# A change to a kernel

A Trainium2 kernel in raw Bass. Each change is traced through the code before it is run; then its result is given, and at the end why.

## The inputs

From the reference program:

~~~python
D_MODEL = 1024
BATCH = 1
SEQ = 1024
DEPTH = 2
DEC_BATCH = 1
DEC_SEQ = 64
PAST_LEN = 1024
CHUNK = 64
D_MIX = D_MODEL
A_WIDTH = D_MIX // 2
A_BLOCKS = 8
A_BLOCK_W = A_WIDTH // A_BLOCKS
CONV_W = 4
LRU_C = 8.0
B_HEAD_DIM = 64
B_WIDTH = D_MIX // 4
B_HEADS = B_WIDTH // B_HEAD_DIM
IDX_HEADS = 8
IDX_DIM = 32
TOPK_MAX = 256
C_HALF = 32
C_HEAD_DIM = 2 * C_HALF
C_WIDTH = D_MIX // 4
C_HEADS = C_WIDTH // C_HEAD_DIM
Q_BLOCK = 128
EPS = 1e-6
IN_SIZES = (A_WIDTH, A_WIDTH, B_WIDTH, B_WIDTH, B_WIDTH, B_WIDTH, IDX_HEADS * IDX_DIM, IDX_DIM, IDX_HEADS,
            C_WIDTH, C_WIDTH, C_WIDTH, C_WIDTH)
D_IN = sum(IN_SIZES)
kernel_name = 'hybrid_rglru_dsa_diffattn_stream_step'
~~~

The reference program's inputs, by name, type and shape:

~~~text
x_prompt: float32 [1, 1024, 1024]
x_sample: float32 [1, 64, 1024]
cache_a_conv: float32 [2, 1, 3, 512]
state_a_h: float32 [2, 1, 512]
cache_b_k: float32 [2, 1, 1024, 4, 64]
cache_b_v: float32 [2, 1, 1024, 4, 64]
cache_b_kidx: float32 [2, 1, 1024, 32]
cache_c_k: float32 [2, 1, 1024, 4, 64]
cache_c_v: float32 [2, 1, 1024, 4, 64]
norm_pre: float32 [2, 1024]
norm_post: float32 [2, 1024]
w_in: float32 [2, 1024, 3368]
w_out: float32 [2, 1024, 1024]
a_conv_w: float32 [2, 4, 512]
a_conv_b: float32 [2, 512]
a_rg_w: float32 [2, 8, 64, 64]
a_rg_b: float32 [2, 512]
a_in_w: float32 [2, 8, 64, 64]
a_in_b: float32 [2, 512]
a_lambda: float32 [2, 512]
c_lam_q1: float32 [2, 32]
c_lam_k1: float32 [2, 32]
c_lam_q2: float32 [2, 32]
c_lam_k2: float32 [2, 32]
c_subln: float32 [2, 64]
~~~

## The kernel

This version passes the check below. Parts that the changes do not touch are left out, as marked.

~~~python
import concourse.bass as bass
from concourse import mybir
from contextlib import ExitStack
DEPTH = 2
P = 128
DM = 1024
KT = DM // P
NPR, NSA = 1024, 64
N = NPR + NSA
NT = 9
SAMPLE = NT - 1
PAST = 1024
AW = 512
AJ = AW // P
# ... lines 15 to 26 left out
UW = 256
# ... lines 28 to 31 left out
RING = 2
# ... lines 33 to 35 left out
def rows(t):
    return P if t < SAMPLE else NSA
def width(t):
    return P * (t + 1) if t < SAMPLE else PAST + NSA
# ... lines 40 to 50 left out
SCORED = [t for t in range(NT) if width(t) > TOPK]
SC0, _at = {}, 0
for _t in SCORED:
    SC0[_t] = _at
    _at += width(_t)
SCW = _at
IXW = SCW // 2 + N
ORDER = [7, SAMPLE, 6, 0, 1, 2, 3, 4, 5]
BITS = 31
SPLITS = [6, 2, BITS - 8]
SHARED = 10
ACT_TILES = [6, 7, SAMPLE]
DVE_TILES = [t for t in SCORED if t not in ACT_TILES]
# ... lines 64 to 76 stand in the diff
ATT = [(t, kind, h) for t in ORDER for kind in "CB" for h in range(units_of(t, kind))]
NTH = [ORDER.index(t) for t, _, _ in ATT]
FIRST = [NTH.index(n) for n in range(NT)] + [len(ATT)]
FIRST_B = [FIRST[n] + 4 for n in range(NT)]
def maps_of(i):
    t, kind, _ = ATT[i]
    return 2 if kind == "C" and t != SAMPLE else 1
def last_map(n, kind):
    i = (FIRST_B[n] if kind == "C" else FIRST[n + 1]) - 1
    return ("qk", i, maps_of(i) - 1)
def proj_steps(t):
    return KT if t == SAMPLE else 2 * KT
# ... lines 89 to 92 left out
def schedule():
    units = ATT
    steps = []
    waiting = []
    finish = []
    hold = [FIRST[ORDER.index(SAMPLE) + 1] + FIRST_PROJ]
    begun = [0]
    def scores(i):
# ... lines 101 to 103 left out
        return [[("qk", i, m)] + ([("qk2", i, m)] if units[i][0] == SAMPLE else []) + [("exp", i, m)]
                for m in range(maps_of(i))]
    def take(i, most):
        new = []
        while waiting and most and i >= hold[0]:
            n, q = waiting.pop(0)
            new.append(("proj", n, q))
            most -= 1
            if q == proj_steps(ORDER[n]) - 1:
                new.append(("square", n))
                late = 2 if mix_place(n + 1) == mix_place(n) else 1
                finish.append((i + 1, n))
                if late == 2:
                    hold[0] = i + 2
        return new
    steps += sum(scores(0), []) + LAST_ROWS
    for i, (t, kind, h) in enumerate(units):
        nk = -(-width(t) // P)
        groups = [("tr", i, g) for g in range(-(-nk // 4))]
        rows_now = [("rows", finish.pop(0)[1])] if finish and finish[0][0] <= i else []
        quota = QUOTA.get(t, 0)
        pv = [("pv", i - 1)] if i else []
        div = [("div", i - 1)] if i else []
        n = NTH[i]
        ytr = []
        if i - FIRST[n] == YTR + 1 and n:
            ytr = [("ytr", n - 1)]
            waiting += [(n - 1, q) for q in range(proj_steps(ORDER[n - 1]))]
        nxt = scores(i + 1)
        one, two = (nxt + [[], []])[:2]
        own = [("comb", i)]
# ... lines 135 to 165 stand in the diff
    steps += new + [("rows", NT - 1)]
    return steps
def front():
    def mm(u, s, p):
        return [("mm", u, s, p, k) for k in range(KT)]
    steps = [("xt", 0), ("xt", 1), ("xt", 2)] + mm("iq", 0, 0) + [("xt", 3)] + mm("iq", 1, 0)
    steps += [("xt", 4), ("xt", 5)] + mm("iq", 0, 1) + [("xt", 6), ("xt", 7), ("xt", 8)] + mm("iq", 1, 1)
    steps += mm("iq", 0, 2) + mm("iq", 1, 2)
    for p in range(2):
        steps += mm("ik", 0, p)
# ... lines 176 to 184 left out
    steps += todo[:KT]
    todo = todo[KT:]
    steps += [("iw",), ("iqs", SCORED[0], 0), ("iqs", SCORED[0], 1)]
    credit = 0.0
    for t in SCORED:
        w = min(width(t), PAST)
        for h in range(HI):
            steps.append(("ix", t, h))
            credit += 0.25 + w / 960 - w / 2400
            if h in (3, 5) and t != SCORED[-1]:
                steps.append(("iqs", SCORED[SCORED.index(t) + 1], h // 4))
            while credit > 0.64 and todo:
                steps.append(todo.pop(0))
                credit -= 0.64
    steps.append(("ixr",))
    todo += [k for u in UNITS[6:10] for s in range(2) for p in range(3) for k in mm(u, s, p)]
    done = 0
    for k in todo:
        steps.append(k)
        if k[4] < KT - 1:
            continue
        done += 1
        steps += after_piece(done)
    for n, (u, g) in enumerate([(u, g) for u in UNITS[10:] for g in range(len(TMG))]):
        if ("tm", u, g) in LAST_ROWS:
            continue
        steps.append(("tm", u, g))
        steps += [("count", b) for b, at in enumerate(COUNTS_AT) if at == n]
    return steps
# ... lines 214 to 218 left out
PAD_C_AT = [FIRST_B[n] if ORDER[n] != SAMPLE else FIRST[n] + 1 for n in range(NT - 1)] + [None]
MAPS = [s for s in STEPS if s[0] == "qk"]
# ... lines 221 to 223 left out
XJOB = {k: n for n, k in enumerate([s for s in FRONT if s[0] in ("xt", "iw", "iqs", "ix", "ixr")])}
# ... lines 225 to 227 left out
TJOB = {k: n for n, k in enumerate([s for s in STEPS if s[0] in ("tr", "ytr")])}
COMBINED = [0 if maps_of(i) == 1 else sum(maps_of(k) == 2 for k in range(i + 1)) for i in range(len(ATT))]
def groups_of(i):
    return -(-(-(-width(ATT[i][0]) // P)) // 4)
def build(nc, x0, w_in, acst, gate_w, npost, w_out, ckT, kidxT, vcache,
# ... lines 233 to 238 left out
    with ctx:
# ... lines 240 to 251 left out
        r_xn, at_xn = region("r_xn", KT * N)
        r_qk, at_qk = region("r_qk", 8 * N)
        r_vg, at_vg = region("r_vg", NT * DM)
        r_ax, at_ax = region("r_ax", AJ * AXW)
        r_ag, at_ag = region("r_ag", AJ * N)
        r_ix, at_ix = region("r_ix", IXW)
        r_sc, at_sc = region("r_sc", SCW + 64)
        r_w, at_w = region("r_w", RING * KT * UW + 320)
# ... lines 260 to 266 left out
        chunk = sb("chunk", P, bf16)
# ... lines 268 to 271 left out
        sm = sb("sm", 256)
        smi = sb("smi", 32, i32)
        xnT = r_xn[:, :].rearrange("p (k n) -> p k n", k=KT)
        kTc = r_xn[:, 0:4 * PAST].rearrange("p (c n) -> p c n", c=4)
        vc = r_xn[:, 4 * PAST:8 * PAST].rearrange("p (k n) -> p k n", k=8)
        wo = r_xn[:, 0:KT * DM].rearrange("p (k n) -> p k n", k=KT)
        qk = r_qk[:, :].rearrange("p (c n) -> p c n", c=8)
# ... lines 279 to 281 left out
        xt = [r_vg[:, t * DM:(t + 1) * DM] for t in range(NT)]
        xsq = r_qk[:, 4 * N:4 * N + DM]
        rl = [r_vg[:, b * N:(b + 1) * N] for b in range(2)]
        ac = [r_vg[:, j * ACW:(j + 1) * ACW] for j in range(AJ)]
        tw = [r_vg[:, (AJ + j) * ACW:(AJ + j + 1) * ACW] for j in range(AJ)]
        tall = r_vg[:, AJ * ACW:2 * AJ * ACW]
        ax = [r_ax[:, j * AXW:(j + 1) * AXW] for j in range(AJ)]
# ... lines 289 to 291 left out
        ag = r_ag[:, :].rearrange("p (j n) -> p j n", j=AJ)
# ... lines 293 to 305 left out
        qb = [rounded("qb_" + b, 4 * P, at)[:, :].rearrange("p (g c n) -> p g c n", g=2, c=2)
              for b, at in (("hi", at_xn + 4 * KT * DM), ("lo", at_w + 4 * 3904))]
# ... lines 308 to 315 left out
        unsel = {t: ixh[:, SC0[t]:SC0[t] + width(t)] for t in SCORED}
        eqs = ixh[:, SCW:SCW + N]
        eqn = r_ix[:, :].bitcast(u16)[:, SCW + N:SCW + 2 * N]
        sc = {t: r_sc[:, SC0[t]:SC0[t] + width(t)] for t in SCORED}
        ex = [r_sc[:, b * N:(b + 1) * N] for b in range(4)]
        ring = [r_w[:, b * KT * UW:(b + 1) * KT * UW].rearrange("p (k n) -> p k n", k=KT) for b in range(RING)]
# ... lines 322 to 326 left out
        wg = r_res[:, :].rearrange("p (j g n) -> p j g n", j=AJ, g=2)
        res = r_res
        res2, gpost2 = (a[:, :].rearrange("p (s b) -> p s b", s=2) for a in (r_res, gpost))
        ssx, rsx = sm[:, 0:NT], sm[:, 16:16 + NT]
        iw = sm[:, 32:32 + NT * HI].rearrange("p (t h) -> p t h", t=NT)
        cnt, need = sm[:, 104:111], sm[:, 112:119]
        sp4, nsp8 = sm[:, 124:128], sm[:, 220:224]
        spt = sm[:, 128:144].rearrange("p (a j) -> p a j", a=4)
        lams = sm[:, 144:148]
        nlam = sm[:, 148:149]
        negm = sm[:, 152:156]
        den = sm[:, 156:160]
        rden = sm[:, 160:164]
        mixc = sm[:, 164:166]
        msc, rsc = sm[:, 168:172], sm[:, 172:176]
        sso, rso, sso2 = sm[:, 176:178], sm[:, 178:180], sm[:, 180:181]
        hl = sm[:, 184:192].rearrange("p (j g) -> p j g", j=AJ)
        cvl = sm[:, 192:216].rearrange("p (j g c) -> p j g c", j=AJ, g=2)
        lamp = sm[:, 216:217]
        v, smask, cb, kb = smi[:, 0:7], smi[:, 7:14], smi[:, 14:21], smi[:, 21:28]
        bits = sb("bits", 32, i32)
        limit, kbf, maskf = sm[:, 224:231], sm[:, 231:238], sm[:, 238:241]
        sti, maski = sm[:, 241:256].bitcast(i32), smi[:, 28:31]
# ... lines 350 to 358 left out
        def sem(name):
            s = ctx.enter_context(nc.semaphore(name))
            SEMS.append(s)
            return s
# ... lines 363 to 371 left out
        x_in = [sem("x_in%d" % t) for t in range(NT)]
        cst_in, wg_zero, wg_in = sem("cst_in"), sem("wg_zero"), sem("wg_in")
        w_ready = [sem("w_ready0"), sem("w_ready1")]
# ... lines 375 to 393 left out
        hl_ready = sem("hl_ready")
        sel_ready = sem("sel_ready")
        cand_ready, act_counted = sem("cand_ready"), sem("act_counted")
        lam_s, lam_e, lam_ready = sem("lam_s"), sem("lam_e"), sem("lam_ready")
        negm_ready, comb_ready = sem("negm_ready"), sem("comb_ready")
        yh_ready, y_ready = sem("yh_ready"), sem("y_ready")
        yT_ready = sem("yT_ready")
        sso_ready, rso_ready, res_ready = sem("sso_ready"), sem("rso_ready"), sem("res_ready")
        xres_in, half_out = sem("xres_in"), sem("half_out")
        cst_next, w_next = sem("cst_next"), sem("w_next")
        end_filled, end_scaled, end_ready = sem("end_filled"), sem("end_scaled"), sem("end_ready")
        carry_sso, carry_rso, carry_mix = sem("carry_sso"), sem("carry_rso"), sem("carry_mix")
        carry_res, carry_stored = sem("carry_res"), sem("carry_stored")
        kc_in, wo_in, gpost_in = sem("kc_in"), sem("wo_in"), sem("gpost_in")
        stored, y_stored, ik_stored = sem("stored"), sem("y_stored"), sem("ik_stored")
        setup = ctx.enter_context(nc.semaphore("setup"))
        bits_made = ctx.enter_context(nc.semaphore("bits_made"))
        diag_made = ctx.enter_context(nc.semaphore("diag_made"))
# ... lines 412 to 425 stand in the diff
                    ins = nc.vector.memset(sm[:, 224 + b:225 + b], float(2 ** (BITS - 1 - b)))
                ins.then_inc(bits_made, 1)
                dve.wait_ge(bits_made, 1)
                nc.vector.tensor_copy(bits[:, 0:BITS], sm[:, 224:224 + BITS]).then_inc(bits_made, 1)
                dve.wait_ge(setup, 4)
                idr = r_xn[:, 0:P]
                nc.vector.tensor_copy(idr, ident[:, :]).then_inc(setup, 1)
                dve.wait_ge(setup, 5)
                fold = r_xn[:, P:P + DI]
                nc.vector.tensor_tensor(fold, idr[:, 0:DI], idr[:, DI:2 * DI], ALU.add).then_inc(setup, 1)
                dve.wait_ge(setup, 6)
                nc.vector.tensor_tensor(fold, fold, idr[:, 2 * DI:3 * DI], ALU.add).then_inc(setup, 1)
                dve.wait_ge(setup, 7)
                nc.vector.tensor_tensor(fold, fold, idr[:, 3 * DI:4 * DI], ALU.add).then_inc(setup, 1)
                dve.wait_ge(setup, 8)
                for n, m in enumerate((selh, sell)):
                    nc.vector.memset(m[:, :].bitcast(f32), 0.0).then_inc(setup, 1)
                    dve.wait_ge(setup, 9 + 3 * n)
                    for g in (n, n + 2):
                        nc.vector.tensor_copy(m[:, DI * g:DI * (g + 1)], fold).then_inc(setup, 1)
            @block.gpsimd
            def _(pool):
                nc.gpsimd.memset(ident[:, :], 0.0).then_inc(setup, 1)
                nc.gpsimd.memset(diagm[:, :], 0.0).then_inc(setup, 1)
                nc.gpsimd.memset(mhalf[:, :], -0.5)
                nc.gpsimd.memset(chunk[:, :], 0.0).then_inc(setup, 1)
                pool.wait_ge(setup, 3)
                nc.gpsimd.memset(chunk[0:64, 64:128], 1.0)
                nc.gpsimd.affine_select(out=ident[:, :], in_=ident[:, :], compare_op=ALU.not_equal, fill=1.0,
                                        base=0, pattern=[[-1, P]], channel_multiplier=1).then_inc(setup, 1)
                nc.gpsimd.affine_select(out=diagm[:, :], in_=diagm[:, :], compare_op=ALU.not_equal, fill=MASKED,
                                        base=0, pattern=[[-1, P]], channel_multiplier=1).then_inc(diag_made, 1)
                nc.gpsimd.memset(diag2[:, :], 0.0).then_inc(diag_made, 1)
                pool.wait_ge(diag_made, 2)
                for h in range(2):
                    nc.gpsimd.tensor_copy(diag2[0:NSA, NSA * h:NSA * (h + 1)], diagm[0:NSA, 0:NSA])
        def on_slot(key, w=3 * BANK, r=P):
            slot = slot_ap[SLOT[key] % 2][0:r, :]
            if ATT[key[1]][0] != SAMPLE and SLOT[key] % 2:
                slot = slot[:, BANK:] if width(ATT[key[1]][0]) > BANK else ps[0:r, BANK:2 * BANK]
            return slot[:, 0:min(w, slot.shape[1])]
        def wait_filled(eng, key):
            n = SLOT[key]
            eng.wait_ge(filled[n % 2], n // 2 + 1)
# ... lines 470 to 509 left out
        def evac_pT(eng, copy, i, g):
            r, w = P, width(ATT[i][0])
# ... lines 512 to 522 left out
        def combine(dve, link, i, f):
            t, kind, h = ATT[i]
            r, w = P, width(t)
            vec = nc.vector
            for m in range(maps_of(i)):
                wait_drained(dve, ("qk", i, m))
            d = [den[0:r, (f + m) % 4:(f + m) % 4 + 1] for m in range(2)]
            rr = [rden[0:r, 2 * (i % 2) + m:2 * (i % 2) + m + 1] for m in range(2)]
            if kind == "B":
                link(vec.reciprocal(rr[0], d[0]))
                return
            if t == SAMPLE:
                link(vec.reciprocal(rr[0], d[0]))
# ... lines 536 to 547 stand in the diff
            vec = nc.vector
            dve.wait_ge(o_filled, i + 1)
            if n >= 2 and kind == "C" and h == 0:
                dve.wait_ge(t_filled, TJOB[("ytr", n - 2)] + 1)
            if kind == "C" and h == 0 and n >= 1:
                dve.wait_ge(y_ready, 2 * n - 1)
            col = (BW if kind == "C" else 0) + DC * h * (4 // units_of(t, kind))
            yy = yt[n % 2][0:r, col:col + DC]
            rr = rden[:, 2 * (i % 2):2 * (i % 2) + 1]
            if t < SAMPLE:
                vec.tensor_scalar(yy, obank[:, 0:DC], rr, None, ALU.mult).then_inc(o_drained, 1)
            elif kind == "C":
                link(vec.tensor_scalar(ysq[NSA:P, :], obank[NSA:P, 0:DC], rr[NSA:P, :], None, ALU.mult))
                link(vec.tensor_copy(ysq[0:NSA, :], ysq[NSA:P, :]))
                vec.scalar_tensor_tensor(yy, obank[0:NSA, 0:DC], rr[0:NSA, :], ysq[0:NSA, :], ALU.mult,
                                         ALU.add).then_inc(o_drained, 1)
            else:
                link(vec.tensor_scalar(ysq[NSA:P, :], obank[NSA:P, DC:2 * DC], rr[NSA:P, :], None, ALU.mult))
                link(vec.tensor_copy(yt[n % 2][0:NSA, col + DC:col + 2 * DC], ysq[NSA:P, :]))
                vec.tensor_scalar(yy, obank[0:NSA, 0:DC], rr[0:NSA, :], None, ALU.mult).then_inc(o_drained, 1)
# ... lines 568 to 571 left out
        for layer in range(DEPTH):
            x_from = y if layer else x0
            has_prev, has_next = layer > 0, layer + 1 < DEPTH
            base = 1 if has_prev else NT
            ended = None if has_next else ("rows", NT - 1)
            deferred = [("square", NT - 1), ("rows", NT - 1)] if has_next else []
            with nc.Block() as block:
                @block.sync
                def _(sp):
                    def load_next(t):
                        r0 = P * t
                        sp.dma_start(xt[t][0:rows(t), :], y[r0:r0 + rows(t), :]).then_inc(x_in[t], 16)
                    def load_unit(u):
                        if u >= RING:
                            wait_ring_filled(sp, UNIT_END[UNITS[u - RING]])
                        sp.dma_start(ring[u % RING], w_in[layer, u]).then_inc(w_ready[u % RING], 16)
                    if has_prev:
                        load_unit(1)
# ... lines 590 to 595 stand in the diff
                    for half in range(2):
                        hp = slice(64 * half, 64 * half + 64)
                        sp.dma_start(wg[hp, :, :, 64 * half:64 * half + 64], gate_w[layer, half])\
                          .then_inc(wg_in, 16)
                    load_unit(2)
                    sp.wait_ge(ikf_ready, 1)
                    sp.dma_start(o_ik[layer], ikf[0:DI, :]).then_inc(ik_stored, 16)
                    def keys_out(u):
                        for n, (uu, s, p) in enumerate(KPIECES):
                            if uu != u:
# ... lines 606 to 609 left out
                            sp.dma_start(o_k[layer, :, (2 if u == "ck" else 0) + s, c0:c0 + cn], kraw_st[b][:, 0:cn])\
# ... lines 611 to 633 left out
                    for u in range(3, len(UNITS)):
                        load_unit(u)
# ... lines 636 to 642 left out
                    sp.dma_start(kTc, ckT[layer]).then_inc(kc_in, 16)
                    sp.dma_start(vc, vcache[layer]).then_inc(kc_in, 16)
                    sp.wait_ge(cvl_done, AJ)
                    sp.dma_start(o_conv[layer], sm[:, 192:216]).then_inc(stored, 16)
                    sp.wait_ge(hl_ready, 1)
                    sp.dma_start(o_h[layer], sm[:, 184:192]).then_inc(stored, 16)
                    tokens_ready(sp)
                    for n, c in enumerate((0, 2)):
                        sp.dma_start(o_v[layer, n, 0:NPR].rearrange("(t p) n -> p t n", p=P),
                                     vg[:, 0:SAMPLE, c * BW:(c + 1) * BW]).then_inc(stored, 16)
                        sp.dma_start(o_v[layer, n, NPR:N], vg[0:NSA, SAMPLE, c * BW:(c + 1) * BW]).then_inc(stored, 16)
                    last = max(i for i, (t, _, _) in enumerate(ATT) if t == SAMPLE)
                    def finish(n):
                        t = ORDER[n]
                        r, r0 = rows(t), P * t
                        if n >= 1:
                            sp.wait_ge(res_ready, n)
                        sp.dma_start(xres[0:r, :], x_from[r0:r0 + r, :]).then_inc(xres_in, 16)
                    def store(n):
                        t = ORDER[n]
                        r, r0 = rows(t), P * t
                        sp.wait_ge(res_ready, n + 1)
                        sp.dma_start(y[r0:r0 + r, :], res[0:r, :]).then_inc(y_stored, 16)
                    if has_prev:
                        sp.wait_ge(carry_stored, 16)
                    sp.wait_ge(sel_ready, len(SCORED))
                    sp.dma_start(gpost, npost[layer]).then_inc(gpost_in, 16)
                    finish(0)
                    for s in STEPS:
                        if s[0] == "qk" and s[2] == 0:
                            n = NTH[s[1]]
                            if s[1] == PAD_C_AT[n] and n + 1 in STACKED:
# ... lines 675 to 683 stand in the diff
                                sp.wait_ge(res_ready, NT)
                                sp.dma_start(y[r0:r0 + P, 0:BANK], res[:, 0:BANK]).then_inc(y_stored, 16)
                                sp.wait_ge(end_ready, 1)
                                sp.dma_start(y[r0:r0 + P, BANK:DM], res[:, BANK:DM]).then_inc(y_stored, 16)
                                continue
                            store(s[1])
                            if s[1] + 1 < NT:
                                finish(s[1] + 1)
                        elif s == ("pv", len(ATT) - 1) and has_next:
                            sp.wait_ge(o_filled, len(ATT))
# ... lines 694 to 696 left out
                            sp.dma_start(ring[0], w_in[layer + 1, 0]).then_inc(w_next, 16)
                            sp.dma_start(cst[:, :], acst[layer + 1]).then_inc(cst_next, 16)
                            for t in EARLY_X[1]:
                                load_next(t)
                    if has_next:
# ... lines 702 to 704 left out
                    sp.wait_ge(y_stored, 16 * (NT - len(deferred) // 2 + (0 if has_next else 1)))
                    sp.wait_ge(stored, 16 * 6)
                    sp.wait_ge(ik_stored, 16)
                @block.gpsimd
                def _(pool):
                    steps = [0]
                    def link(ins):
                        steps[0] += 1
                        ins.then_inc(pool_step, 1)
                        pool.wait_ge(pool_step, steps[0])
# ... lines 715 to 740 left out
                    for j in range(AJ):
# ... lines 742 to 744 left out
                    for j in range(AJ):
# ... lines 746 to 752 left out
                    pool.wait_ge(gx_done, AJ)
                    pool.wait_ge(root_ready, 1)
                    for j in range(AJ):
                        nc.gpsimd.tensor_tensor(ac[j], ac[j], tw[j], ALU.mult).then_inc(u_ready, 1)
                    for j in range(AJ):
# ... lines 758 to 765 left out
                    pool.wait_ge(ya_ready, AJ)
# ... lines 767 to 792 left out
                    def pad_c(n):
                        t, r = ORDER[n], rows(ORDER[n])
                        cols = slice(P * t, P * t + r)
                        if t == SAMPLE:
                            wait_filled(pool, last_map(n - 1, "C"))
                            for g in range(4):
                                rg = slice(CHALF * g, CHALF * (g + 1))
                                ins = nc.gpsimd.tensor_copy(qsc[rg, g // 2, :, g % 2, :],
                                                            qk[rg, QK0["cq"]:QK0["cq"] + 2, cols])
# ... lines 802 to 810 left out
                        for g in range(4):
                            rg = slice(CHALF * g, CHALF * (g + 1))
                            nc.gpsimd.tensor_copy(qc[0][rg, g // 2, g % 2, :, 0:r],
                                                  qk[rg, QK0["cq"]:QK0["cq"] + 2, cols]).then_inc(qc_hi, 1)
                            pool.wait_ge(qc_hi, 4 * len(before) + g + 1)
                        for g in range(4):
                            rg = slice(CHALF * g, CHALF * (g + 1))
                            nc.gpsimd.tensor_tensor(qc[1][rg, g // 2, g % 2, :, 0:r],
                                                    qk[rg, QK0["cq"]:QK0["cq"] + 2, cols],
# ... lines 820 to 822 left out
                    def pad_b(n):
                        t, r = ORDER[n], rows(ORDER[n])
                        cols = slice(P * t, P * t + r)
                        if t == SAMPLE:
                            wait_filled(pool, last_map(n - 1, "B"))
                            for g in range(2):
                                rg = slice(DB * g, DB * (g + 1))
                                ins = nc.gpsimd.tensor_copy(qsb[rg, :, g, :], qk[rg, QK0["bq"]:QK0["bq"] + 2, cols])
# ... lines 831 to 839 left out
                        for g in range(2):
                            rg = slice(DB * g, DB * (g + 1))
                            nc.gpsimd.tensor_copy(qb[0][rg, g, :, 0:r],
                                                  qk[rg, QK0["bq"]:QK0["bq"] + 2, cols]).then_inc(qb_hi, 1)
                            pool.wait_ge(qb_hi, 2 * len(before) + g + 1)
                        for g in range(2):
                            rg = slice(DB * g, DB * (g + 1))
                            nc.gpsimd.tensor_tensor(qb[1][rg, g, :, 0:r], qk[rg, QK0["bq"]:QK0["bq"] + 2, cols],
# ... lines 848 to 852 left out
                    for s in STEPS:
                        if s[0] == "qk" and s[2] == 0:
# ... lines 855 to 857 left out
                            if s[1] == FIRST[n] and n:
# ... lines 859 to 861 left out
                        if s[0] == "pv":
# ... lines 863 to 882 left out
                            if has_next and s[1] == len(ATT) - 1:
                                for k, tt in enumerate(EARLY_X[0]):
                                    root_x(tt, base + k + 1)
                        elif s[0] == "square":
# ... lines 887 to 890 left out
                            if ORDER[n] == SAMPLE or (n == NT - 1 and not has_next):
# ... lines 892 to 896 left out
                        elif s[0] == "rows":
# ... lines 898 to 909 left out
                            if has_next and n == NT - 2:
                                for k, tt in enumerate(EARLY_X[1] + [NEXT_LATE]):
                                    root_x(tt, base + len(EARLY_X[0]) + k + 1)
                @block.scalar
                def _(act):
                    def square_x(t, n, src):
# ... lines 916 to 918 left out
                        nc.scalar.activation(xsq[0:r, :], src[0:r, :], ACT.Square,
                                             accum_out=ssx[0:r, t:t + 1]).then_inc(ss_ready, 1)
                    if has_prev:
                        b = (NT - 1) % 2
                        nc.scalar.activation(xsq.rearrange("p (s b) -> p s b", s=2), mixbs[mix_place(NT - 1)], ACT.Square,
                                             accum_out=sso[:, b:b + 1]).then_inc(carry_sso, 1)
                    else:
                        for t in range(NT):
                            act.wait_ge(x_in[t], 16)
                            square_x(t, t + 1, xt[t])
# ... lines 929 to 937 left out
                    def evac_fm(u, s, p):
# ... lines 939 to 970 left out
                        elif u in ("ck", "bk"):
# ... lines 972 to 976 left out
                            if u == "bk" and s == p == 0:
                                act.wait_ge(h_ready, 2 * AJ)
# ... lines 979 to 986 left out
                        else:
                            scale = {"cq": CHALF ** -0.5, "bq": DB ** -0.5}.get(u, 1.0)
                            ins = nc.scalar.activation(qk[:, QK0[u] + s, c0:c0 + cn], src, ACT.Copy, scale=scale)
                        drains_ring(ins, key)
                    def weights_out():
                        key = ("iw",)
                        wait_x_filled(act, key)
                        nc.scalar.activation(sm[:, 32:32 + SAMPLE * HI], on_x(key, SAMPLE * HI), ACT.Copy)
                        drains_x(nc.scalar.activation(sm[0:NSA, 32 + SAMPLE * HI:32 + NT * HI],
# ... lines 996 to 1006 left out
                    def relu_out(key, n):
# ... lines 1008 to 1016 left out
                        r, w = rows(t), min(width(t), PAST)
# ... lines 1018 to 1043 left out
                    def rows_out(u, g):
# ... lines 1045 to 1047 left out
                        if u == UNITS[10] and g == 0:
                            act.wait_ge(ya_ready, AJ)
# ... lines 1050 to 1069 left out
                    for s in FRONT:
                        if s[0] == "mm" and s[4] == KT - 1:
                            evac_fm(s[1], s[2], s[3])
                        elif s[0] == "root":
                            act.wait_ge(m2_ready, AJ)
# ... lines 1075 to 1090 left out
                    for s in STEPS:
                        if s in deferred:
                            continue
                        if s[0] == "exp":
                            i, m = s[1], s[2]
                            r, w = P, width(ATT[i][0])
                            c = nmap % 4
                            act.wait_ge(negm_ready, nmap + 1)
                            if i >= 2:
                                last = TJOB[("tr", i - 2, groups_of(i - 2) - 1)]
                                act.wait_ge(t_filled, last + 1)
                            ins = nc.scalar.activation(ex[2 * (i % 2) + m][0:r, 0:w], on_slot(("qk", i, m), w, r), ACT.Exp,
                                                       bias=negm[0:r, c:c + 1], accum_out=den[0:r, c:c + 1])
                            drains(ins, ("qk", i, m))
                            nmap += 1
                        elif s[0] == "tm":
                            rows_out(s[1], s[2])
                        elif s[0] == "tr" and ATT[s[1]][1] == "C":
                            i, g = s[1], s[2]
                            evac_pT(act, nc.scalar.copy, i, g)
                        elif s[0] == "ytr":
                            n = s[1]
                            t = ORDER[n]
                            r = rows(t)
                            act.wait_ge(t_filled, TJOB[s] + 1)
                            src = tbank.rearrange("p (c n) -> p c n", c=4)[:, :, 0:r]
                            dst = yT4[:, t, :, 1, :, 0:r]
                            nc.scalar.activation(dst, src.rearrange("p (a c) n -> p a c n", a=2), ACT.Copy)\
                              .then_inc(t_drained, 1)
                            if has_next and n == NT - 1:
                                for k, tt in enumerate(EARLY_X[1]):
                                    act.wait_ge(x_in[tt], 16 if has_prev else 32)
                                    square_x(tt, base + len(EARLY_X[0]) + k + 1, xt[tt])
                                act.wait_ge(res_ready, NT - 1)
                                square_x(NEXT_LATE, base + NT - 1, res)
                        elif s == ("div", len(ATT) - 1) and has_next:
                            for k, tt in enumerate(EARLY_X[0]):
                                act.wait_ge(x_in[tt], 16 if has_prev else 32)
                                square_x(tt, base + k + 1, xt[tt])
                        elif s[0] == "square":
                            n = s[1]
                            r = rows(ORDER[n])
                            halves = n == NT - 1 and not has_next
# ... lines 1134 to 1140 left out
                            if halves:
                                act.wait_ge(end_filled, 1)
                                nc.scalar.activation(mixsq2[:, 0, :], mixb[:, 0, :], ACT.Square,
                                                     accum_out=sso2[:, :])
                                act.wait_ge(mix_filled, n + 1)
                                nc.scalar.activation(mixsq2[:, 1, :], mixb[:, 1, :], ACT.Square,
                                                     accum_out=sso[:, n % 2:n % 2 + 1]).then_inc(sso_ready, 1)
                                continue
                            if ORDER[n] == SAMPLE:
                                act.wait_ge(y_stored, 16 * n)
                                nc.scalar.activation(res2[0:r, 1, :], mixb[NSA:P, 1, :], ACT.Copy).then_inc(half_out, 1)
                                nc.scalar.activation(mixsq2[0:r, 0, :], mixb[0:r, 0, :], ACT.Square,
                                                     accum_out=sso[0:r, n % 2:n % 2 + 1])
                                act.wait_ge(half_out, 1)
                                nc.scalar.activation(mixsq2[0:r, 1, :], res2[0:r, 1, :], ACT.Square,
                                                     accum_out=sso2[0:r, :]).then_inc(sso_ready, 1)
                                continue
                            nc.scalar.activation(mixsq2[0:r, :, :], mixb[0:r, :, :], ACT.Square,
                                                 accum_out=sso[0:r, n % 2:n % 2 + 1]).then_inc(sso_ready, 1)
                @block.vector
                def _(dve):
                    steps = [0]
                    def link(ins):
                        steps[0] += 1
                        ins.then_inc(dve_step, 1)
                        dve.wait_ge(dve_step, steps[0])
# ... lines 1167 to 1175 left out
                    lam = cst[:, C_LAM:C_LAM + AJ]
                    vec.scalar_tensor_tensor(spt[:, 0, :], lam, -1.0, lam, ALU.mult, ALU.max).then_inc(sp_e, 1)
                    def scale_x(t, n, src):
                        r = rows(t)
                        dve.wait_ge(rs_ready, n)
                        vec.tensor_scalar(xt[t][0:r, :], src[0:r, :], rsx[0:r, t:t + 1], None,
                                          ALU.mult).then_inc(xs_ready, 1)
                    if not has_prev:
                        scale_x(0, 1, xt[0])
                    for t in range(NT):
                        if not has_prev and t + 1 < NT:
                            scale_x(t + 1, t + 2, xt[t + 1])
# ... lines 1188 to 1195 left out
                        key = ("xt", t)
                        wait_x_filled(dve, key)
                        src = on_x(key, DM).rearrange("p (k n) -> p k n", k=KT)[:, :, 0:r]
                        g = cst[:, C_GPRE:C_GPRE + KT].unsqueeze(2).to_broadcast([P, KT, r])
# ... lines 1200 to 1206 left out
                    link(vec.reciprocal(q, q))
# ... lines 1208 to 1225 left out
                    for key in list(RINGJOB)[:2 * len(TOKENS) + 2]:
                        _, u, c, p = key
# ... lines 1228 to 1239 left out
                    for j in range(AJ):
# ... lines 1241 to 1247 left out
                    for t in SCORED:
                        r, w = rows(t), min(width(t), PAST)
# ... lines 1250 to 1274 left out
                    for j in range(AJ):
                        wait_unit(dve, "ax%d" % (j // 2), j % 2)
                        wcol = [cst[:, C_CONVW + AJ * k + j:C_CONVW + AJ * k + j + 1] for k in range(TAPS)]
# ... lines 1278 to 1284 left out
                    for t in SCORED:
                        if t != SAMPLE:
                            vec.memset(sc[t][0:64, width(t) - 64:width(t)], LOWEST)
# ... lines 1288 to 1298 left out
                    for c, t in enumerate(SCORED):
                        vec.memset(limit[:, c:c + 1], float(width(t) - TOPK * (2 if t in ACT_TILES else 1)))
# ... lines 1301 to 1332 left out
                    def settle():
                        va, sa = v[:, ND:NS], smask[:, ND:NS]
                        low, high, one, two, ca = (sti[:, 3 * q:3 * q + 3] for q in range(5))
# ... lines 1336 to 1339 left out
                        link(vec.tensor_tensor(one, low, carry, ALU.bitwise_and))
                        link(vec.tensor_tensor(low, low, m16, ALU.bitwise_and))
                        link(vec.tensor_tensor(high, va, mhi, ALU.bitwise_and))
                        link(vec.tensor_tensor(high, high, one, ALU.add))
                        link(vec.tensor_tensor(two, high, low, ALU.bitwise_or))
# ... lines 1345 to 1354 left out
                    dve.wait_ge(decay_done, AJ)
                    dve.wait_ge(gx_done, AJ)
# ... lines 1357 to 1371 left out
                    dve.wait_ge(h_ready, 2 * AJ)
# ... lines 1373 to 1402 left out
                    for s in STEPS:
# ... lines 1404 to 1424 left out
                        elif s[0] == "rows" and s not in deferred:
# ... lines 1426 to 1429 left out
                            if n == 0:
                                dve.wait_ge(gpost_in, 16)
# ... lines 1432 to 1457 left out
                def _(pe):
# ... lines 1459 to 1490 left out
                    def unit_in(u):
                        n = UNITS.index(u)
                        loaded = n // RING + (0 if has_prev and n % RING == 0 else 1)
                        if loaded:
                            pe.wait_ge(w_ready[n % RING], 16 * loaded)
                        return ring[n % RING]
                    def channels(u, s, p, k):
# ... lines 1498 to 1512 left out
                        if k == 0:
                            unit_in(u)
                            wait_ring_free(key)
                            if u == "iq":
                                t = min(3 * p + 2, SAMPLE)
                                wait_x_drained(pe, ("xt", t))
                                wait_x_drained(pe, ("xt", t - 1))
                        ins = nc.tensor.matmul(on_ring(key, cn), w[:, k, P * s:P * (s + 1)],
                                               xnT[:, k, c0:c0 + cn], start=(k == 0), stop=(k == KT - 1))
                        if k == KT - 1:
# ... lines 1523 to 1543 left out
                    def index(t, h):
# ... lines 1545 to 1551 left out
                        for c0, b0, cn in even_pieces(min(width(t), PAST)):
# ... lines 1553 to 1572 left out
                    def token_rows(u, g):
# ... lines 1574 to 1577 left out
                        if t0 == SAMPLE:
                            for k in range(KT):
                                for j in range(2):
                                    ins = nc.tensor.matmul(on_ring(key)[NSA * j:NSA * (j + 1), 0:BW // 2],
                                                           xnT[:, k, NPR:N], w[:, k, BW // 2 * j:BW // 2 * (j + 1)],
                                                           start=(k == 0), stop=(k == KT - 1))
                            fills_ring(ins, key)
                            return
                        for t in range(t0, t1):
                            for k in range(KT):
                                ins = nc.tensor.matmul(on_ring(key)[:, BW * (t - t0):BW * (t - t0 + 1)],
                                                       xnT[:, k, P * t:P * (t + 1)], w[:, k, :],
                                                       start=(k == 0), stop=(k == KT - 1))
                        fills_ring(ins, key)
                    for s in FRONT:
                        if s[0] == "xt":
# ... lines 1594 to 1596 left out
                        elif s[0] == "iw":
                            head_weights()
                            pe.wait_ge(setup, 14)
# ... lines 1600 to 1620 left out
                    for s in STEPS:
                        if s[0] in ("qk", "qk2"):
                            i, m = s[1], s[2]
                            t, kind, h = ATT[i]
                            r, w = P, width(t)
                            if t == SAMPLE and not seen_sample:
                                pe.wait_ge(kc_in, 32)
                                seen_sample = True
                            parts = pieces(w)
                            if t == SAMPLE:
                                parts = parts[:1] if s[0] == "qk" else parts[1:]
                            s = ("qk", i, m)
# ... lines 1633 to 1650 left out
                            for c0, cn in parts:
# ... lines 1652 to 1667 left out
                                elif diag:
                                    ins = nc.tensor.matmul(out[:, cn - P:cn], diagm[:, :], chunk[:, :],
# ... lines 1670 to 1674 left out
                        elif s[0] == "tr":
                            i, g = s[1], s[2]
                            r, w = P, width(ATT[i][0])
# ... lines 1678 to 1682 left out
                            elif g == 0:
                                wait_drained(pe, ("qk", i, 0))
# ... lines 1685 to 1689 left out
                        elif s[0] == "pv":
                            i = s[1]
                            t, kind, h = ATT[i]
                            r, w = P, width(t)
# ... lines 1694 to 1708 left out
                        elif s[0] == "ytr":
# ... lines 1710 to 1718 left out
                        elif s[0] == "proj":
                            n, part = s[1], s[2]
# ... lines 1721 to 1723 left out
                            if part == 0:
                                if same_place(n):
                                    pe.wait_ge(mix_drained, same_place(n)[-1] + 1)
                                if mix_place(n) == 2:
                                    wait_drained(pe, MAPS[-1])
                                    wait_drained(pe, MAPS[-2])
                                if not same_place(n):
                                    wide = FIRST[ORDER.index(SAMPLE) + (1 if n == 0 else 2)] - 1
                                    wait_drained(pe, ("qk", wide, 0))
                                    wait_drained(pe, ("qk", wide - 1, 0))
                                pe.wait_ge(t_drained, TJOB[("ytr", n)] + 1)
# ... lines 1735 to 1740 stand in the diff
                                for j in range(2):
                                    ins = nc.tensor.matmul(mixb[NSA * j:NSA * (j + 1), j, :], yk,
                                                           wo[:, k, BANK * j:BANK * (j + 1)],
                                                           start=(k == 0), stop=(k == KT - 1))
                            else:
                                half = part // KT
                                ins = nc.tensor.matmul(mixb[:, half, :], yk, wo[:, k, BANK * half:BANK * (half + 1)],
                                                       start=(k == 0), stop=(k == KT - 1))
                            if part == proj_steps(t) - 1:
                                ins.then_inc(mix_filled, 1)
                            elif n == NT - 1 and part == KT - 1 and not has_next:
# ... lines 1752 to 1755 left out
def kernel(x_prompt, x_sample, cache_a_conv, state_a_h, cache_b_k, cache_b_v, cache_b_kidx, cache_c_k, cache_c_v,
           norm_pre, norm_post, w_in, w_out, a_conv_w, a_conv_b, a_rg_w, a_rg_b, a_in_w, a_in_b, a_lambda,
# ... lines 1758 to 1770 left out
    w = np.asarray(w_in).reshape(L, KT, P, at).transpose(0, 2, 1, 3)
# ... lines 1772 to 1775 left out
    for u in UNITS:
        if u == "ik":
            fill = np.zeros((L, P, KT, UW - P - HI), f)
# ... lines 1779 to 1782 left out
    def channels(a, n):
        return np.asarray(a).reshape(L, n, AJ, P).transpose(0, 3, 1, 2)
    buf = np.asarray(cache_a_conv).reshape(L, 3, AJ, P).transpose(0, 3, 2, 1)
    init = np.array([[0.8 - 0.6 * math.exp(-0.3 * l), 1.0 - (0.8 - 0.6 * math.exp(-0.3 * l))] for l in range(L)], f)
    lamv = np.concatenate([np.asarray(a) for a in (c_lam_q1, c_lam_k1, c_lam_q2, c_lam_k2)], axis=1)
    acst = np.concatenate([
# ... lines 1789 to 1791 left out
        np.asarray(norm_pre).reshape(L, KT, P).transpose(0, 2, 1),
# ... lines 1793 to 1795 left out
    gate_w = gate_w.reshape(L, AJ, 2, 2, 64, 64).transpose(0, 2, 4, 1, 3, 5)
    def heads_first(a):
        return np.asarray(a).reshape(L, PAST, 2, P).transpose(0, 3, 2, 1)
    arrays = {
        "x0": np.concatenate([np.asarray(x_prompt)[0], np.asarray(x_sample)[0]], axis=0),
        "w_in": w_units,
# ... lines 1802 to 1804 left out
        "w_out": np.asarray(w_out).reshape(L, KT, P, DM).transpose(0, 2, 1, 3),
# ... lines 1806 to 1811 left out
    outs = {"y": (N, DM), "o_k": (L, P, 4, N), "o_ik": (L, DI, N), "o_v": (L, 2, N, BW),
            "o_conv": (L, P, AJ * 2 * 3), "o_h": (L, P, AJ * 2)}
# ... lines 1814 to 1819 left out
    o_conv = o_conv.reshape(L, P, AJ, 2, 3).transpose(3, 0, 4, 2, 1).reshape(2, L, 1, 3, AW)
    o_h = o_h.reshape(L, P, AJ, 2).transpose(3, 0, 2, 1).reshape(2, L, 1, AW)
# ... lines 1822 to 1830 left out
~~~

## The check

Each version is built for the chip and then run in the instruction-level simulator with its race detector on. The run must end, and the outputs must be finite and agree with the reference within bounds. A version can fail by a data race, a semaphore race, a deadlock, NaN or inf, wrong values, a read of memory that it has not written, or a refusal by the build. The simulator fills memory that was never written with NaN and refuses most reads of bytes that still belong to an earlier tile.

## Change 1, to the kernel above

~~~diff
--- before.py
+++ after.py
@@ -64,13 +64,14 @@
 ND = len(DVE_TILES)
 NS = len(SCORED)
 COUNTS_AT = [3, 4, 4, 5, 6, 6, 7, 8, 8, 9]
-FIRST_PROJ = 3
+FIRST_PROJ = 1
 QUOTA = {0: 3, 1: 2, 2: 2, 3: 3, 4: 2, 5: 2, 6: 1}
 YTR = 2
 NARROW_MIX = (1, 3)
 LATE, NEXT_LATE = ORDER[-1], ORDER[-2]
 EARLY_X = [[0, 1, 2], [t for t in range(3, NT) if t not in ORDER[-2:]]]
 NARROW_END = 7
+FIRST_X = 3
 LAST_ROWS = [("tm", "cv", 3), ("tm", "cv", 4)]
 def units_of(t, kind):
     return 2 if (t, kind) == (SAMPLE, "B") else 4
@@ -135,31 +136,34 @@
         plain = t == SAMPLE or kind == "B"
         if len(groups) == 1:
             head = one[:-1] + ytr + one[-1:] + own if plain else own + one[:-1] + ytr + one[-1:]
-            steps += head + take(i, 1) + pv + two + take(i, quota - 1) + groups + div + rows_now
+            soon = rows_now if width(t) > 2 * P else []
+            steps += head + take(i, 1) + pv + soon + two + take(i, quota - 1) + groups + div
+            steps += [] if soon else rows_now
         elif t == SAMPLE:
             ahead = []
             if i + 2 < len(units) and maps_of(i + 1) == maps_of(i + 2) == 1:
                 ahead = scores(i + 2)[0]
-            steps += one[:-1] + ytr + one[-1:] + own + rows_now + two[:-1]
+            early = i == FIRST[n]
+            steps += one[:-1] + ytr + ([] if early else one[-1:]) + own + rows_now + two[:-1]
             if ahead and len(ahead) == 3:
-                steps += groups[:1] + ahead[:1] + groups[1:2] + ahead[1:2] + groups[2:] + pv + ahead[2:] + div
+                steps += groups[:1] + (one[-1:] if early else []) + ahead[:1] + groups[1:2] + ahead[1:2] + groups[2:] + pv + ahead[2:] + div
             elif ahead:
                 steps += groups[:1] + ahead[:1] + groups[1:2] + pv + groups[2:] + ahead[1:] + div
             else:
                 steps += groups[:1] + two[-1:] + pv + groups[1:] + div
         elif plain:
-            steps += one[:-1] + ytr + one[-1:] + own + take(i, 1) + groups[:1] + two + rows_now
-            steps += take(i, quota - 1) + pv + div + groups[1:]
+            steps += one[:-1] + ytr + one[-1:] + own + take(i, 1) + groups[:1] + two
+            steps += take(i, quota - 1) + pv + div + groups[1:] + rows_now
         else:
             steps += own + one[:-1] + ytr + two[:-1] + take(i, 1) + groups[:1] + rows_now + one[-1:] + two[-1:]
             steps += take(i, quota - 1) + pv + div + groups[1:]
     last = len(units)
     hold[0] = last
     steps += [("pv", last - 1), ("div", last - 1)]
-    while waiting:
+    while len(waiting) > 2:
         hold[0] = last
-        steps += take(last, 2 * KT)
-    steps += [("ytr", NT - 1)] + [("rows", n) for _, n in finish]
+        steps += take(last, len(waiting) - 2)
+    steps += [("ytr", NT - 1)] + take(last, 2) + [("rows", n) for _, n in finish]
     waiting += [(NT - 1, q) for q in range(proj_steps(ORDER[-1]))]
     hold[0] = last
     new = take(last, 2 * KT)
@@ -412,14 +416,15 @@
         with nc.Block() as block:
             @block.sync
             def _(sp):
-                for t in range(NT):
-                    r0 = P * t
-                    sp.dma_start(xt[t][0:rows(t), :], x0[r0:r0 + rows(t), :]).then_inc(x_in[t], 16)
+                for t in range(FIRST_X):
+                    sp.dma_start(xt[t][:, :], x0[P * t:P * (t + 1), :]).then_inc(x_in[t], 16)
                     if t == 1:
                         sp.dma_start(cst[:, :], acst[0]).then_inc(cst_in, 16)
-                    if t == 2:
-                        sp.dma_start(ring[0], w_in[0, 0]).then_inc(w_ready[0], 16)
-                sp.dma_start(ring[1], w_in[0, 1]).then_inc(w_ready[1], 16)
+                sp.dma_start(ring[0], w_in[0, 0]).then_inc(w_ready[0], 16)
+            @block.scalar
+            def _(act):
+                act.wait_ge(setup, 3)
+                nc.scalar.activation(sm[64:P, 200:201], chunk[64:P, 0:1], ACT.Square)
             @block.vector
             def _(dve):
                 for b in range(BITS):
@@ -536,12 +541,12 @@
                 r1 = rr[0][NSA:P, :]
                 link(vec.tensor_tensor(r1, r1, nlam[NSA:P, :], ALU.mult))
                 return
-            vec.reciprocal(rr[0], d[0])
             link(vec.reciprocal(rr[1], d[1]))
             cf = mixc[0:r, i % 2:i % 2 + 1]
             link(vec.tensor_scalar(cf, d[0], rr[1], nlam[0:r, :], ALU.mult, ALU.mult))
             e0, e1 = ex[2 * (i % 2)][0:r, 0:w], ex[2 * (i % 2) + 1][0:r, 0:w]
             vec.scalar_tensor_tensor(e0, e1, cf, e0, ALU.mult, ALU.add).then_inc(comb_ready, 1)
+            link(vec.reciprocal(rr[0], d[0]))
         def divide(dve, i, link):
             t, kind, h = ATT[i]
             n, r = NTH[i], rows(t)
@@ -590,6 +595,11 @@
                         r0 = P * LATE
                         sp.wait_ge(carry_res, 1)
                         sp.dma_start(y[r0:r0 + P, :], res[:, :]).then_inc(carry_stored, 16)
+                    else:
+                        for t in range(FIRST_X, NT):
+                            r0 = P * t
+                            sp.dma_start(xt[t][0:rows(t), :], x0[r0:r0 + rows(t), :]).then_inc(x_in[t], 16)
+                        load_unit(1)
                     for g in range(4):
                         sp.dma_start(ikc[DI * g:DI * (g + 1), :], kidxT[layer]).then_inc(ikc_in, 16)
                     sp.wait_ge(wg_zero, 1)
@@ -675,9 +685,12 @@
                                 cross_c(n + 1)
                             if s[1] == FIRST[n] and n in STACKED[1:]:
                                 cross_b(n)
+                        elif s == ("qk2", last, 0):
+                            wait_filled(sp, ("qk", last, 0))
+                            sp.dma_start(wo[:, 0:AJ, :], w_out[layer, :, 0:AJ, :]).then_inc(wo_in, 16)
                         elif s == ("pv", last):
                             sp.wait_ge(o_filled, last + 1)
-                            sp.dma_start(wo, w_out[layer]).then_inc(wo_in, 16)
+                            sp.dma_start(wo[:, AJ:KT, :], w_out[layer, :, AJ:KT, :]).then_inc(wo_in, 16)
                         elif s[0] == "rows" and s not in deferred:
                             if s == ended:
                                 r0 = P * LATE
@@ -1735,6 +1748,8 @@
                             if n == 0 and part == 0:
                                 pe.wait_ge(wo_in, 16)
                                 pe.wait_ge(ya_ready, AJ)
+                            if n == 0 and part == AJ:
+                                pe.wait_ge(wo_in, 32)
                             k = part % KT
                             yk = ag[:, k, P * t:P * t + r] if k < AJ else yTb[k - AJ][t][:, 0:r]
                             if t == SAMPLE:
~~~

### Trace

1. Hunks in diff order.
   - `FIRST_PROJ` 3→1: first unit that may carry `proj` steps. `FIRST_X = 3` is new.
   - Single-group branch: `rows_now` moves after `pv` for widths above 256.
   - SAMPLE branch: `one[-1:]` of the first unit moves after `groups[:1]`.
   - Plain branch: `rows_now` moves behind `groups[1:]`.
   - Tail of `schedule()`: two `proj` steps are kept back and emitted after `("ytr", NT - 1)`.
   - Setup block: x tiles 0 to 2 and unit 0 only; new ACT Square from `chunk` into `sm[64:P, 200:201]`.
   - `combine`: the reciprocal of `d[0]` moves behind `comb_ready`.
   - Layer 0 SP: x tiles 3 to 8 and `load_unit(1)`.
   - `wo` load split in halves on `wo_in`, with PE waits at 16 and 32.

2. New setup ACT instruction. Does `setup` 3 prove the memset of `chunk`? Pool's increments 1 to 3 are `ident`, `diagm`, `chunk`; its fourth sits behind `pool.wait_ge(setup, 3)`, and the vector increments start after `setup` 4. Only those three can make 3. Pool's later `chunk[0:64, 64:128]` write is on partitions 0-63, while ACT reads 64-127, column 0. The destination, column 200, lies in `cvl` (192:216), away from the vector's 224+ columns. No overlap.

3. Moved x loads. `x_in[t]` still gets one 16 per tile before `act.wait_ge(x_in[t], 16)`. Nothing printed in layer 0 touches `r_vg` ahead of them. Unit 1 gets `w_ready[1]` = 16, and `unit_in` computes 1//2 + 1 = 1, so it waits for 16. Layer 1 keeps its own `load_unit(1)`. Counts agree.

4. `combine`. The chain is now reciprocal `rr[1]` (linked), `cf` (linked), the combine, then reciprocal `rr[0]` (linked). Can ACT overwrite `den` column f%4 first? That needs the exp of map f+4, in unit i+2 at the earliest, gated by `negm_ready` f+5. For a two-map unit `own` stands first in its branch, and only unit i+1's maps (f+2, f+3) can precede or follow closely. The vector produces f+5 after this linked op. `divide` reads `rr` later on the same engine behind the link. Closed.

5. Memory side of the `wo` split. `wo[:, 0:4]` is `r_xn` columns 0:4096, exactly `kTc`; `wo[:, 4:8]` is 4096:8192, exactly `vc`. The first half waits for `("qk", last, 0)` to be filled, the last score read of the keys on the in-order PE; the second waits `o_filled` last+1, the last value read. The bytes are free in both cases.

6. Semaphore side of the split. What can meet `pe.wait_ge(wo_in, 16)`? SP issues half 1, then waits for `o_filled`, then issues half 2; it never waits for half 1 to finish. PE's wait comes at `proj` (0, 0), in unit FIRST[2]+1, after `pv` of the last SAMPLE unit. So both DMAs may be in flight while PE waits for 16. The Trainium skill's DMA page says completion is not FIFO per issuing engine, and that two in-flight DMAs sharing one semaphore can satisfy an intermediate count before the first has landed. This is a real weakness: a wait that mixed increments can meet. Whether the detector treats two DMAs of one SP queue as ordered cannot be read off the printed code.

7. Schedule supply. Unit starts: tile 7 has 8 units, SAMPLE 4+2 = 6, so FIRST = 0, 8, 14, 22, 30, 38, 46, 54, 62, end 70. `hold[0]` = 14+1 = 15. Maximum takes:
   - tile 6, quota 1: units 15..21 give 7;
   - tile 0, quota 3: 24;
   - tiles 1 and 2: 16 each;
   - tile 3: 24;
   - tiles 4 and 5: 16 each.
   
   The sum is 7+24+16+16+24+16+16 = 119. Demand for n = 0..7 is 7·16 + 8 = 120. Holds set by equal `mix_place` can only lower the supply. Hence at the tail `waiting` is never empty, and its last element is `("proj", 7, 15)`.

8. Tail by hand. `while len(waiting) > 2` takes `len(waiting) - 2`, repeating after any hold, so one or two steps remain. If only one or two remained at entry, the loop is skipped with `hold[0] = last`. Then comes `[("ytr", NT - 1)] + take(last, 2) + rows`. The evaluation is left to right, so `finish` holds n = 7 before the comprehension and `("rows", 7)` is present. `take` appends `("square", 7)` only after `proj` 15 of n = 7. The order is therefore `ytr 8`, last `proj` of 7, `square 7`, `rows 7`. Before the change `square 7` preceded `ytr 8`.

9. Does ACT tolerate that swap? In layer 0, `has_next` holds and the `ytr` branch for n = 8 ends with `act.wait_ge(res_ready, NT - 1)`, i.e. 8, followed by `square_x(NEXT_LATE, base + NT - 1, res)`. `NEXT_LATE` is `ORDER[-2]` = tile 4, n = 7, so `res` must hold the result of rows 7. SP confirms the counting: `store(n)` waits `res_ready` n+1, one increment per rows step. So 8 needs rows 7.

10. What does rows 7 need? Its scale comes from `sso`, written by ACT's `("square", 7)` branch with `.then_inc(sso_ready, 1)`, then Pool's root (`rso_ready`) and the vector's rows. The Pool and vector lines are left out, but the names `sso`, `rso` and the printed ACT producer fix the chain. `deferred` contains only n = 8, so square 7 is not skipped elsewhere. ACT walks STEPS in order: it waits for `res_ready` 8 at `ytr 8`, while the square that leads to it stands behind in ACT's own stream. Rows 0..6 bring `res_ready` to 7 and no more.

11. Could another engine free ACT? PE continues: it runs the last two `proj` steps and increments `mix_filled`. Nobody but ACT computes the square. The vector stops at rows 7, Pool at square 7 and SP at `store(7)`. The loop is closed.

12. Remaining moves. A `rows_now` that moves within its unit moves `mix_drained`, but PE's next projection into the same place waits for `mix_drained`. The moved SAMPLE exp keeps its order relative to the next unit's scores. Slot mapping lines are left out, so that ordering cannot be checked further.

13. Weighing. The ACT wait for `res_ready` 8 placed before `square 7` stops layer 0 on every schedule, because 119 takes never cover 120 steps. The shared `wo_in` wait is met earlier in time, yet depends on how the DMA completions and the detector are modelled. The forecast is a hang at the end of layer 0, with a semaphore race on `wo_in` as the second candidate.

Verdict before the run: it deadlocks (chance of passing: 4 in 100).

### Result

The version failed with a semaphore race.

~~~text
SemaphoreRace: PE (I-6163) waits for semaphore $206 wo_in >= 16, which can be met by SP (I-331) (incremented it to 16) and also by SP (I-339) (incremented it to 32): on hardware the wait may pass after either.
~~~

## Trying a fix

Step 6 found it: I-331 and I-339 are likely the two `wo` halves taking `wo_in` ($206) to 16 and 32; I-6163 is PE's wait for 16. SP must order them. Steps 9 to 11's separate ACT cycle needs its block behind `square 7`.

~~~diff
--- before.py
+++ after.py
@@ -691,4 +691,5 @@
                         elif s == ("pv", last):
                             sp.wait_ge(o_filled, last + 1)
+                            sp.wait_ge(wo_in, 16)
                             sp.dma_start(wo[:, AJ:KT, :], w_out[layer, :, AJ:KT, :]).then_inc(wo_in, 16)
                         elif s[0] == "rows" and s not in deferred:
@@ -1131,5 +1132,5 @@
                             nc.scalar.activation(dst, src.rearrange("p (a c) n -> p a c n", a=2), ACT.Copy)\
                               .then_inc(t_drained, 1)
-                            if has_next and n == NT - 1:
+                        elif s == ("rows", NT - 2) and has_next:
                                 for k, tt in enumerate(EARLY_X[1]):
                                     act.wait_ge(x_in[tt], 16 if has_prev else 32)
~~~

SP's new wait orders every increment of the second half after the first half's count, and the first DMA needs nothing later from SP. ACT now reaches `square 7` before waiting for `res_ready` 8, with the order of the `ss_ready` increments unchanged. No semaphore or space is added. The remaining risk is in left-out Pool and vector lines and in the moved SAMPLE exp, which the first fault may hide. Chance of passing: 77 in 100.

The patched version passed the check.

The run confirms that both hunks together pass the check; neither was tested alone, and the patched version was not run on a chip. The SP wait cures the race. "SP must order them" is too strong: a semaphore for the second half would do as well. The patch gives up any overlap of the two `wo` transfers. Moving the ACT block is supported by the printed step order; no run showed that hang. That `rows` 7 depends on `square` 7 is inferred from the printed names, because the Pool and vector lines are left out.

## Why change 1 failed

An intermediate count proves the transfers that it counts only if each increment on the same semaphore that the wait does not count is ordered after the wait, or after the increments that the wait counts. Here the second half's increments were ordered after neither; the patch orders them after the first half's. The Trainium skill's DMA page says why issue order is not enough: completion is not FIFO per issuing engine. A chip could compute wrong values: PE could multiply by leftover `kTc` bytes. Before the change, one DMA and one wait for its full count protected the read.

The trace in hindsight. Step 6 found the pair and the right rule, then left it open: "Whether the detector treats two DMAs of one SP queue as ordered cannot be read off the printed code." The page it cited already denies that order, and the check lists a semaphore race among the failures. Step 13 then put the hang first, although it noted that the `wo_in` wait "is met earlier in time". That wait stands at unit 15 of 70; the suspected hang stands in the tail of layer 0.

The order in steps 8 to 11 holds on recount, and there is a more direct proof than step 7's totals: n = 7 enters `waiting` at unit 65 and gets at most 10 of its 16 steps before the tail. ACT's `act.wait_ge(res_ready, NT - 1)` at `ytr` 8 therefore precedes `square` 7. The patched version lacks that order: the code now sits under `s == ("rows", NT - 2)`, after `square` 7.

To carry over. When one DMA is split into two on the same semaphore, check that the second's increments are ordered after the wait for the first count, or after the first's full count. If neither holds, that count does not prove that the first half has landed, even from one issuing engine.
